# A change to a kernel

A Trainium2 kernel in Tile. Each change is traced through the code before it is run; then its result is given, and at the end why.

## The inputs

From the reference program:

~~~python
D_MODEL = 2048
BATCH = 1
SEQ = 256
DEPTH = 1
MIX_WIDTH = D_MODEL
DIFF_WIDTH = MIX_WIDTH // 2
MLA_WIDTH = MIX_WIDTH - DIFF_WIDTH
DH_DIFF = 64
DV_DIFF = 2 * DH_DIFF
H_DIFF = DIFF_WIDTH // DV_DIFF
QK_NOPE = 128
QK_ROPE = 64
QK_HEAD = QK_NOPE + QK_ROPE
V_MLA = 128
H_MLA = MLA_WIDTH // V_MLA
Q_LORA = 512
KV_LORA = 256
ROPE_THETA = 10000.0
D_FF = ((8 * D_MODEL + 3 * 256 - 1) // (3 * 256)) * 256
REL_BUCKETS = 32
REL_MAX_DIST = 128
Q_BLOCK = 128
EPS = 1e-6
Q_DIFF_COLS = H_DIFF * 2 * DH_DIFF
K_DIFF_COLS = H_DIFF * 2 * DH_DIFF
V_DIFF_COLS = H_DIFF * DV_DIFF
IN_COLS = Q_DIFF_COLS + K_DIFF_COLS + V_DIFF_COLS + Q_LORA + KV_LORA + QK_ROPE
CONV_WIDTH = D_MODEL // 2
CONV_K = 3
HEAD_DIM = 128
ATTN_WIDTH = D_MODEL // 2
N_HEADS = ATTN_WIDTH // HEAD_DIM
D_FF_2 = 4 * D_MODEL
BLOCK_Q = 128
SPLIT_SIZES = (CONV_WIDTH, CONV_WIDTH, CONV_WIDTH,
               ATTN_WIDTH, ATTN_WIDTH, ATTN_WIDTH,
               N_HEADS, D_MODEL, D_MODEL)
def setup_inputs(seed=0):
    out = dict(first_inputs(seed))
    for name, value in second_inputs(seed + 1).items():
        if name != "x":
            out[name + "_2"] = value
    return out
def setup_inputs(seed=0):
    import zlib
    import numpy as np
    out = dict(_drawn_inputs(seed))
    spreads = {}
    factors = {'g_norm1': 8.0,
     'g_q_diff': 8.0,
     'g_k_diff': 8.0,
     'lambda_vecs': 8.0,
     'g_subln': 8.0,
     'g_q_a': 8.0,
     'g_kv_a': 8.0,
     'g_q_mla': 8.0,
     'g_k_mla': 8.0,
     'g_norm2': 6.931,
     'g_mix_2': 3.077,
     'b_gate_2': 8.0,
     'g_mlp_2': 15.387,
     'g_final_2': 7.314,
     'b_f_2': 4.275}
    for name, (base, spread) in spreads.items():
        noise = np.random.default_rng([zlib.crc32(name.encode()), seed]).standard_normal(out[name].shape)
        drawn = base * np.exp(spread * noise) if base else spread * noise
        out[name] = __import__('jax').numpy.asarray(drawn.astype(out[name].dtype))
    for name, factor in factors.items():
        out[name] = (out[name] * factor).astype(out[name].dtype)
    return out
~~~

## The kernel

This version passes the check below. Parts that the changes do not touch are left out, as marked.

~~~python
import math
from collections import deque
from contextlib import ExitStack
import numpy as np
import concourse.bass as bass
import concourse.tile as tile
from concourse import mybir
F32 = mybir.dt.float32
F32R = mybir.dt.float32r
AF = mybir.ActivationFunctionType
ALU = mybir.AluOpType
AX = mybir.AxisListType
P = 128
S = 256
D = 2048
EPS = 1e-6
H = 8
LAMBDA_INIT = 0.8 - 0.6 * math.exp(-0.3 * 0)
# ... lines 19 to 28 stand in the diff
    cst[:, C_ID:C_ID + P] = np.eye(P)
    cst[:, C_TRI:C_TRI + P] = i[:, None] <= i[None, :]
    cst[:, C_ONE:C_ONE + P] = 1.0
    cst[:, C_CAUS:C_CAUS + P] = np.where(i[None, :] <= i[:, None], 0.0, -1e30)
    pos = np.arange(S, dtype=np.float32)
    inv = (np.float32(1.0) / np.float32(10000.0) ** (np.arange(0, 64, 2, dtype=np.float32) / np.float32(64)))
    ang = (pos[:, None] * inv.astype(np.float32)[None, :]).astype(np.float32)
# ... lines 36 to 47 left out
class Buffers:
    def __init__(self, pool, shape, n, name, dtype=F32):
        self.pool, self.shape, self.name, self.dtype = pool, shape, name, dtype
        self.q, self.at, self.low, self.count, self.closing = deque(range(n)), {}, n, 0, None
    def get(self, dtype=None):
        assert self.q, f"out of {self.name}"
        i = self.q.popleft()
        self.low = min(self.low, len(self.q))
        self.count += 1
        if not isinstance(i, int):
            self.at[id(i)] = i, i
            return i
        t = self.pool.tile(self.shape, dtype or self.dtype, name=f"{self.name}{i}_{self.count}", tag=f"{self.name}{i}")
        self.at[id(t)] = i, t
        return t
    def put(self, t):
        i = self.at.pop(id(t))[0]
        if self.closing and not isinstance(i, int):
            self.check()
        else:
            self.q.append(i)
    def lend(self, views):
        self.q.extend(views)
    def retire(self, then):
        self.q = deque(i for i in self.q if isinstance(i, int))
        self.closing = then
        self.check()
    def check(self):
        if self.closing and all(isinstance(i, int) for i, _ in self.at.values()):
            self.closing()
            self.closing = None
class Banks:
    def __init__(self, banks, name):
        self.q, self.name, self.low = deque(banks), name, len(banks)
    def get(self):
        assert self.q, f"out of {self.name}"
        v = self.q.popleft()
        self.low = min(self.low, len(self.q))
        return v
    def put(self, v):
        self.q.append(v)
class Task:
# ... lines 90 to 97 left out
    def drain(self):
        while not self.done:
            self.step()
class Chunk:
    def __init__(self, w, row, nkt, col, n, lhs, done, need=None, after=None):
        self.w, self.row, self.nkt, self.col, self.n = w, row, nkt, col, n
# ... lines 104 to 110 stand in the diff
        m = per(i)
        out += o[:m]
        o = o[m:]
        out.append(w)
    return out + o
class Kernel:
    def __init__(self, tc, I, out, ctx):
        self.tc, self.nc, self.I, self.out = tc, tc.nc, I, out
        pool = ctx.enter_context(tc.tile_pool(name="sb", bufs=1))
        psum = ctx.enter_context(tc.tile_pool(name="ps", bufs=1, space=bass.MemoryType.PSUM))
        dram = ctx.enter_context(tc.tile_pool(name="dr", bufs=1, space=bass.MemoryType.DRAM))
        self.pool, self.dram = pool, dram
# ... lines 123 to 129 stand in the diff
        self.tp = Banks(banks[4:6], "transpose banks")
        self.att = Banks(banks[6:8], "attention banks")
        self.cst = pool.tile([P, N_CST], F32, name="cst")
        self.ident = self.cst[:, C_ID:C_ID + P]
        self.ones = self.cst[:, C_ONE:C_ONE + P]
# ... lines 135 to 142 stand in the diff
        return self.pool.tile([P, n], F32, name=name or f"sm{self.small_n}")
    def task(self, gen):
        t = Task(gen)
        self.side.append(t)
        return t
    def tick(self):
        for t in list(self.side):
            t.step()
        self.side = [t for t in self.side if not t.done]
    def drain(self, *tasks):
        for t in tasks:
            t.drain()
    def mm(self, out, lhsT, rhs, start=True, stop=True):
        self.nc.tensor.matmul(out, lhsT, rhs, start=start, stop=stop)
    def tr(self, out, in_):
        n = in_.shape[0]
        self.nc.tensor.transpose(out, in_, self.cst[:n, C_ID:C_ID + n])
    def rsqrt(self, out, ss, n, scale=None):
        nc = self.nc
        w = out.shape[-1]
        k = 1.0 if scale is None else 1.0 / scale ** 2
        nc.vector.tensor_scalar(out, ss, k / n, k * EPS, op0=ALU.mult, op1=ALU.add)
        nc.gpsimd.tensor_tensor(out, out, self.mhalf[:, :w], op=ALU.pow)
    @staticmethod
    def actv(slot):
        return slot.rearrange("p (h k t) -> p h k t", h=2, k=4)
# ... lines 169 to 337 stand in the diff
        nc = self.nc
        if sec in (2, 5):
            bb = self.nats.get()
            self.row_bcast(bb, self.I["b_ada"], sec * D + k0 * P, 512)
        yield
        ps = self.att.get()
        if sec in (2, 5):
            self.mm(ps, self.ones, acc)
            nc.vector.tensor_tensor(self.gt(k0 // 4), ps, bb, op=ALU.add)
            self.nats.put(bb)
        else:
            for j in range(nkt):
                self.mm(ps[:, j:j + 1], acc[:, j * P:(j + 1) * P], self.ones[:, 0:1])
            b = self.colB[:, 16 * sec + k0:16 * sec + k0 + nkt]
            dst = self.mod[:, sec, k0:k0 + nkt]
            nc.vector.tensor_tensor(dst, ps[:, :nkt], b, op=ALU.add)
            if sec in (1, 4):
                gr = R_G1 if sec == 1 else R_G2
                nc.vector.scalar_tensor_tensor(dst, dst, 1.0, self.colA[:, gr + k0:gr + k0 + nkt],
# ... lines 357 to 362 stand in the diff
        nc = self.nc
        v = self.actv(slot)
        if scale is None:
            a, b = kts[0], kts[-1] + 1
            src = ps[:, :(b - a) * P].rearrange("p (k t) -> p k t", t=P)
            nc.scalar.copy(v[:, 0, a:b], src)
            nc.vector.tensor_tensor(v[:, 1, a:b], src, v[:, 0, a:b].bitcast(F32), op=ALU.subtract)
            return
        for i, kt in enumerate(kts):
            src = ps[:, i * P:(i + 1) * P]
            nc.scalar.activation(v[:, 0, kt], src, AF.Copy, scale=scale(kt))
            nc.vector.scalar_tensor_tensor(v[:, 1, kt], src, scale(kt), v[:, 0, kt].bitcast(F32),
                                           op0=ALU.mult, op1=ALU.subtract)
    def tr4(self, nat):
        ps = self.tp.get()
        for j in range(4):
            self.tr(ps[:, j * P:(j + 1) * P], nat[:, j * P:(j + 1) * P])
        return ps
    def nat_to_T(self, nat, slot, delay=1):
        for _ in range(delay):
            yield
        ps = self.tr4(nat)
        self.put_T(slot, ps)
        self.tp.put(ps)
    def sq_sum(self, src, out):
        j = self.nats.get()
        self.nc.scalar.activation(j[:, :src.shape[-1]], src, AF.Square, accum_out=out)
        self.nats.put(j)
    def norm(self, t, hT, gain=None, mod=None, prep=None):
        nc = self.nc
        ss, r = self.nss[:, t:t + 1], self.nr[:, t:t + 1]
        nc.vector.tensor_reduce(ss, self.ssp[:, t, :], axis=AX.X, op=ALU.add)
        self.rsqrt(r, ss, D)
        yield
        pend = []
        for c in range(5):
            if c < 4:
                xn = self.nats.get()
                xs = self.x[:, t, c * 512:(c + 1) * 512]
                if gain is not None:
# ... lines 403 to 405 left out
                pend.append(xn)
            if c > 0:
# ... lines 408 to 410 left out
                if mod is None:
                    self.put_T(slot, ps)
                else:
                    a, sh = mod
                    for j in range(4):
                        kt = 4 * (c - 1) + j
                        src, dst = ps[:, j * P:(j + 1) * P], xn[:, j * P:(j + 1) * P]
                        if j % 2:
                            nc.scalar.activation(dst, src, AF.Identity, scale=a[:, kt:kt + 1], bias=sh[:, kt:kt + 1])
                        else:
                            nc.vector.tensor_scalar(dst, src, a[:, kt:kt + 1], sh[:, kt:kt + 1], op0=ALU.mult, op1=ALU.add)
                    self.put_T(slot, xn)
                self.tp.put(ps)
                self.nats.put(xn)
            yield
    def start(self):
# ... lines 427 to 458 stand in the diff
        self.nss, self.nr = self.small(2, "nss"), self.small(2, "nr")
# ... lines 460 to 488 stand in the diff
            for c in range(4):
# ... lines 490 to 495 stand in the diff
            for t in range(2):
                xn = self.nats.get()
                nc.scalar.activation(xn, self.x[:, t, c * 512:(c + 1) * 512], AF.Copy, scale=self.nr[:, t:t + 1])
                ps = self.tr4(xn)
                nc.vector.tensor_copy(dst[:, :, t], ps.rearrange("p (k s) -> p k s", s=P))
                self.tp.put(ps)
                self.nats.put(xn)
            yield
    def tables(self):
        nc, I = self.nc, self.I
        hot, rel, flip = self.nats.get(), self.small(H, "rel"), self.nats.get()
        nc.gpsimd.dma_start(hot[:32, :], I["hot"])
        nc.gpsimd.dma_start(rel[:32], I["rel_bias"])
        nc.gpsimd.dma_start(flip[:, :256], I["flip"])
        gtail, lvs = flip[:, 256:384], self.nats.get()
        nc.gpsimd.dma_start(gtail[:, 0:64], I["g_q_mla"][0:1, P:192].broadcast_to([P, 64]))
# ... lines 512 to 519 stand in the diff
        self.att.put(ps)
        vec = self.dram.tile([H, 512], F32, name="vec")
        nc.gpsimd.dma_start(vec, hot[:H, :])
# ... lines 523 to 527 left out
        e2 = self.small(2, "e2")
        nc.vector.tensor_reduce(e2, pr.rearrange("p (a b) -> p a b", b=64), axis=AX.X, op=ALU.add)
        nc.scalar.activation(e2, e2, AF.Exp)
        nc.vector.scalar_tensor_tensor(self.lam, e2[:, 0:1], LAMBDA_INIT, e2[:, 1:2], op0=ALU.add, op1=ALU.subtract)
        self.nats.put(lvs)
        yield
        for t in range(2):
            cos, sin = flip[:, P + t * 64:P + t * 64 + 32], flip[:, P + t * 64 + 32:P + t * 64 + 64]
            for a in range(2):
                g1, g2 = gtail[:, a * 64:a * 64 + 32], gtail[:, a * 64 + 32:a * 64 + 64]
                nc.gpsimd.tensor_tensor(self.cg[:, a, t, 0:32], g1, cos, op=ALU.mult)
                nc.gpsimd.tensor_tensor(self.cg[:, a, t, 32:64], g2, cos, op=ALU.mult)
                nc.vector.scalar_tensor_tensor(self.sg[:, a, t, 0:32], g2, -1.0, sin, op0=ALU.mult, op1=ALU.mult)
                nc.gpsimd.tensor_tensor(self.sg[:, a, t, 32:64], g1, sin, op=ALU.mult)
        self.t5 = [self.slots.get() for _ in range(4)]
        hk = {}
        for h in range(H + 2):
# ... lines 545 to 547 left out
            if h > 1:
                g = h - 2
                ps = self.att.get()
                self.mm(ps[:, :384], flip[:, :P], hk[g][:, :384])
                nc.scalar.copy(self.t5[g // 2][:, (g % 2) * 384:(g % 2) * 384 + 384], ps[:, :384])
                self.att.put(ps)
                self.nats.put(hk[g])
            yield
        self.nats.put(flip)
    def t5_bias(self, h, t):
        o = (h % 2) * 384 + (P if t == 0 else 0)
# ... lines 559 to 565 stand in the diff
            self.h1[g] = [self.slots.get(F32R), self.slots.get(F32R)]
        for a in range(o, o + nkt, 2):
            h32 = self.nats.get()
            hv = h32.rearrange("p (k t s) -> p k t s", k=2, t=2)
            for j in range(2):
                kt = 4 * g + a + j
                nc.vector.tensor_scalar(h32[:, j * S:(j + 1) * S], src[:, a + j], self.mod[:, 1, kt:kt + 1],
                                        self.mod[:, 0, kt:kt + 1], op0=ALU.mult, op1=ALU.add)
            for t in range(2):
                v = self.actv(self.h1[g][t])
                nc.scalar.copy(v[:, 0, a:a + 2], hv[:, :, t])
                nc.vector.tensor_tensor(v[:, 1, a:a + 2], hv[:, :, t], v[:, 0, a:a + 2].bitcast(F32), op=ALU.subtract)
            self.nats.put(h32)
        if o + nkt == 4:
            self.slots.put(self.xnT[g])
    def phase_b(self):
        nc = self.nc
# ... lines 583 to 595 stand in the diff
                dst = self.proj[name][:, t * 512:t * 512 + n]
                if k0 == 0:
                    nc.scalar.copy(dst, ps)
                else:
                    nc.vector.tensor_tensor(dst, ps, dst, op=ALU.add)
                if k0 + nkt == 16:
                    self.proj_done(name, t)
            def after():
                if name == order[-1] and (k0 + nkt) % 4 == 0:
                    for s in self.h1[k0 // 4]:
                        self.slots.put(s)
            def lhs(t, kt):
# ... lines 608 to 614 stand in the diff
        elif t == 1 and name[0] in "qk":
            self.qk_tasks[name] = self.task(self.qk_norm(name))
        elif t == 1:
            self.v_done.add(name)
    def latent(self, name, t):
        nc = self.nc
        n, g, nk = (512, R_GQA, 4) if name == "cq" else (256, R_GKVA, 2)
        src = self.proj[name][:, t * 512:t * 512 + n]
        ss = self.lat[:, (0 if name == "cq" else 2) + t:(0 if name == "cq" else 2) + t + 1]
        self.sq_sum(src, ss)
        self.rsqrt(ss, ss, n)
        if name == "ckv":
            pe = self.proj[name][:, t * 512 + 256:t * 512 + 320]
# ... lines 628 to 632 left out
            nc.gpsimd.tensor_tensor(kp, kp, tmp[:, 0:64], op=ALU.add)
            self.nats.put(tmp)
        yield
        xn = self.nats.get()
        nc.scalar.activation(xn[:, :n], src, AF.Copy, scale=ss)
        yield
        ps = self.tp.get()
        for j in range(nk):
            self.tr(ps[:, j * P:(j + 1) * P], xn[:, j * P:(j + 1) * P])
        if name == "cq":
            slot = self.cqT[t] = self.slots.get(F32R)
            self.put_T(slot, ps, lambda kt: self.colA[:, g + kt:g + kt + 1])
        else:
            if t == 0:
                self.ckvT = self.slots.get(F32R)
            self.put_T(self.ckvT, ps, lambda kt: self.colA[:, g + kt % 2:g + kt % 2 + 1], kts=range(2 * t, 2 * t + 2))
        self.tp.put(ps)
        self.nats.put(xn)
        if t == 1:
            self.slots.put(self.proj[name])
    def qk_norm(self, name):
# ... lines 654 to 656 left out
        for t in range(2):
            src = self.proj[name][:, t * 512:(t + 1) * 512]
            sq = self.nats.get()
            nc.gpsimd.tensor_tensor(sq, src, src, op=ALU.mult)
            nc.vector.tensor_reduce(ss[:, t * 8:t * 8 + 8], sq.rearrange("p (a b) -> p a b", b=64), axis=AX.X, op=ALU.add)
            self.nats.put(sq)
        self.rsqrt(ss, ss, 64, scale=0.125 if name[0] == "q" else None)
        yield
        yield
        if name[0] == "k":
            for t in range(2):
                src = self.proj[name][:, t * 512:(t + 1) * 512].rearrange("p (a b) -> p a b", b=64)
                nc.vector.tensor_tensor(src, src, ss[:, t * 8:t * 8 + 8].unsqueeze(2).broadcast_to([P, 8, 64]), op=ALU.mult)
    def pipe(self, items, every=1):
        live, k, nxt = [], 0, 0
        while nxt < len(items) or live:
            if nxt < len(items) and items[nxt][2](items[nxt][3]) and len(self.nats.q) >= 3:
                live.append((k, items[nxt], {}))
# ... lines 675 to 685 left out
        ps = self.tp.get()
        for i, src in enumerate(pairs):
# ... lines 688 to 690 left out
        ps = self.tp.get()
# ... lines 692 to 696 left out
        ps = self.att.get()
# ... lines 698 to 701 left out
        ps = self.tp.get()
# ... lines 703 to 867 left out
    def phase_c(self):
        nc, I = self.nc, self.I
# ... lines 870 to 887 left out
        def need(t):
            self.drain(*self.latent_tasks)
# ... lines 890 to 909 left out
        c1 = []
        for pr in range(4):
            c1 += mk_q(pr).raws() + mk_kv(pr).raws()
        def mk_o(half, n):
            src = [self.aT, self.bT][half]
            def lhs(t, kt):
                v = self.actv(src[t, kt // 4])
                return v[:, 0, kt % 4], v[:, 1, kt % 4]
# ... lines 918 to 923 left out
            def need(t):
                if half:
                    self.drain(self.attention)
# ... lines 927 to 929 left out
        c2 = [r for n in range(4) for r in mk_o(0, n).raws()]
        c3 = [r for n in range(4) for r in mk_o(1, n).raws()]
# ... lines 932 to 944 left out
    def run_attention(self):
        items = [(h, t) for h in range(H) for t in range(2)]
# ... lines 947 to 954 left out
        return self.task(self.pipe([(d, range(9), d_ready, it) for it in items]
                                   + [(m, range(6), m_ready, it) for it in items]))
    def hT_lhs(self, hT):
        def lhs(t, kt):
            v = self.actv(hT[t, kt // 4])
            return v[:, 0, kt % 4], v[:, 1, kt % 4]
# ... lines 961 to 964 left out
    def ffn(self, hT, need, up, ups, d_ff, w_down, gate, last_after):
# ... lines 966 to 975 left out
        def downs(cs, last):
            def lhs(t, kt):
                v = self.actv(uT[t, cs[0] + kt // 4])
                return v[:, 0, kt % 4], v[:, 1, kt % 4]
            def need_u(t):
                self.drain(*[self.utask[t, c] for c in cs])
# ... lines 982 to 996 left out
        items = []
# ... lines 998 to 1003 left out
    def ffn1(self, hT, need):
        nc, I = self.nc, self.I
        lhs = self.hT_lhs(hT)
# ... lines 1007 to 1024 left out
    def ffn2(self, hT, need):
        nc, I = self.nc, self.I
        lhs = self.hT_lhs(hT)
# ... lines 1028 to 1038 left out
    def mixer(self, hT, need):
        nc, I = self.nc, self.I
        W = I["w_in_2"]
        lhs = self.hT_lhs(hT)
# ... lines 1043 to 1047 left out
        items = []
        def qk_chunk(i):
            nm = ("q", "k")[i // 2] + str(i % 2)
# ... lines 1051 to 1055 left out
        def v_chunk(i):
            def done(t, ps):
                a = i * 344
                while a < (i + 1) * 344:
                    b = min((i + 1) * 344, (a // 512 + 1) * 512)
                    src = ps[:, a - i * 344:b - i * 344]
                    if a < 1024:
                        nm = f"v{a // 512}"
# ... lines 1064 to 1079 left out
        for j in range(2):
# ... lines 1081 to 1094 left out
            def cb_after(st=st, j=j):
                st["task"].drain()
# ... lines 1097 to 1110 left out
        for n in range(4):
# ... lines 1112 to 1137 left out
            def co_need(t):
                self.drain(*self.conv_tasks)
# ... lines 1140 to 1149 left out
            def ao_need(t):
                self.fox.drain()
# ... lines 1152 to 1163 left out
        def m_lhs(t, kt):
            if kt % 4 == 0:
                self.mT_tasks[t, kt // 4].drain()
# ... lines 1167 to 1222 left out
        ps = self.att.get()
# ... lines 1224 to 1231 left out
    def fox_stages(self):
# ... lines 1233 to 1238 left out
        def s0(it, st):
# ... lines 1240 to 1245 left out
            self.tp.put(ps)
            ps = self.att.get()
            self.mm(ps[:, :S], self.lf[:, 0, h:h + 1].broadcast_to([P, P]), tri1, stop=False)
            self.mm(ps[:, P:S], self.lf[:, 1, h:h + 1].broadcast_to([P, P]), self.tri, start=False)
            dd = self.nats.get()
            caus = self.cst[:, C_CAUS:C_CAUS + P]
            nc.vector.tensor_scalar(dd[:, P:S], ps[:, :P], -1.0, self.cnat[:, 1, h:h + 1], op0=ALU.mult, op1=ALU.add)
            for t in range(2):
                nc.vector.scalar_tensor_tensor(dd[:, 2 * t * P:2 * t * P + P], caus, self.cnat[:, t, h:h + 1],
                                               ps[:, t * P:t * P + P], op0=ALU.add, op1=ALU.subtract)
            self.att.put(ps)
            self.dqk[h] = (qk, dd)
        def s1(it, st):
# ... lines 1259 to 1261 left out
            ps = self.att.get()
            self.mm(ps[:, :n], qk[:, t * P:(t + 1) * P], qk[:, S:S + n])
            L = dd[:, 0:P] if t == 0 else dd[:, P:P + S]
            nc.vector.scalar_tensor_tensor(L, ps[:, :n], P ** -0.5, L, op0=ALU.mult, op1=ALU.add)
            self.att.put(ps)
# ... lines 1267 to 1277 left out
        def s4(it, st):
# ... lines 1279 to 1282 left out
            self.att.put(ps)
            if t and h % 4 == 3:
                for nm in "qkv":
                    self.slots.put(qkv[f"{nm}{h // 4}"])
# ... lines 1287 to 1292 left out
    def final_norm(self, t, gains):
        nc = self.nc
        ss, r = self.nss[:, t:t + 1], self.nr[:, t:t + 1]
        nc.vector.tensor_reduce(ss, self.ssp[:, t, :], axis=AX.X, op=ALU.add)
# ... lines 1297 to 1301 left out
        yield
    def load_gain(self, name):
        s = [self.slots.get(), self.slots.get()]
        src = self.I[name]
        for i in range(2):
            self.row_bcast(s[i], src, i * 1024, 1024)
# ... lines 1308 to 1319 stand in the diff
        c1, c2, c3 = self.phase_c()
# ... lines 1321 to 1329 stand in the diff
            norms[2, t].drain()
        def need3(t):
            norms[3, t].drain()
        def need4(t):
# ... lines 1334 to 1340 stand in the diff
            self.add(its)
        self.pos = 0
        self.pump()
        self.run(b_items[0])
        self.run(b_items[1])
        self.t5_task = self.task(self.tables())
        for its in b_items[2:-1]:
            self.run(its)
# ... lines 1349 to 1360 stand in the diff
        self.free_gt()
# ... lines 1362 to 1386 stand in the diff
    def on_last(self, items, f):
        ch = [it for it in items if it[0] == "w"][-1][1]
        old = ch.done
# ... lines 1390 to 1392 left out
        ch.done = done
# ... lines 1394 to 1401 left out
_INS = ["x", "c", "rel_bias", "w_ada", "b_ada", "g_norm1", "w_in", "g_q_diff", "g_k_diff", "lambda_vecs", "g_subln",
        "g_q_a", "w_q_b", "g_kv_a", "w_kv_b", "g_q_mla", "g_k_mla", "w_out", "g_norm2", "w_gate", "w_up", "w_down",
        "g_mix_2", "w_in_2", "b_f_2", "b_gate_2", "conv_w_2", "w_conv_out_2", "w_attn_out_2", "w_mix_out_2",
        "g_mlp_2", "w_ff1_2", "w_ff2_2", "g_final_2"]
def kernel(**inputs):
# ... lines 1407 to 1413 left out
    data = {name: _np.ascontiguousarray(inputs[name]) for name in _INS}
    data.update(shape_constants())
    for name, a in data.items():
        if name in _LAYERED:
            a = a.reshape(a.shape[1:])
        elif a.ndim == 1:
            a = a.reshape(1, -1)
        arrays[f"in_{name}_dram"] = a
        args[name] = nc.dram_tensor(f"in_{name}_dram", a.shape, _mybir.dt.from_np(a.dtype), kind="ExternalInput").ap()
    out = nc.dram_tensor("out_0_dram", (1, S, D), F32, kind="ExternalOutput").ap()
# ... lines 1424 to 1427 left out
~~~

## The check

Each version is built for the chip and then run in the instruction-level simulator with its race detector on. The run must end, and the outputs must be finite and agree with the reference within bounds. A version can fail by a data race, a semaphore race, a deadlock, NaN or inf, wrong values, a read of memory that it has not written, or a refusal by the build. The simulator fills memory that was never written with NaN and refuses most reads of bytes that still belong to an earlier tile. Tile gives a tile its slot at its first write; tiles of one tag take their slots in the order in which the code first writes them, while other ready work may be reordered; a deadlock over slots is found when the kernel is built.

## Change 1, to the kernel above

~~~diff
--- before.py
+++ after.py
@@ -19,10 +19,11 @@
 D_FF = 5632
 D_FF2 = 8192
 C_ID, C_TRI, C_ONE, C_CAUS, N_CST = 0, 128, 256, 384, 512
-R_C, R_G1, R_G2, R_GQA, R_GKVA, R_CONV, R_GQD, R_GKD, R_GSUB, R_GQM, R_GKM, N_ROWS = (
-    0, 16, 32, 48, 52, 54, 78, 79, 80, 81, 82, 83)
+R_G2, R_GQA, R_GKVA, R_CONV, R_GQD, R_GKD, R_GSUB, R_GQM, R_GKM, N_ROWS = (
+    0, 16, 20, 22, 46, 47, 48, 49, 50, 51)
+R_G1 = 64
 KG = [(0, 2), (2, 2), (4, 4), (8, 4), (12, 4)]
-N_SLOT, N_NAT, N_RING = 20, 7, 11
+N_SLOT, N_NAT, N_RAW, N_UNIT = 20, 7, 8, 7
 def shape_constants():
     cst = np.zeros((P, N_CST), np.float32)
     i = np.arange(P)
@@ -104,7 +105,7 @@
         self.lhs, self.done, self.need, self.after = lhs, done, need, after
         self.ps = [None, None]
     def raws(self):
-        return [("w", self, k, min(4, self.nkt - k)) for k in range(0, self.nkt, 4)]
+        return [("w", self, k) for k in range(0, self.nkt, 2)]
 def weave(ws, others, per):
     out, o = [], list(others)
     for i, w in enumerate(ws):
@@ -123,7 +124,8 @@
         self.x = pool.tile([P, 2, D], F32, name="x_res")
         self.slots = Buffers(pool, [P, 1024], N_SLOT, "slot")
         self.nats = Buffers(pool, [P, 512], N_NAT, "nat")
-        self.ring = Buffers(pool, [P, 2048], N_RING, "ring")
+        self.rawb = Buffers(pool, [P, 1024], N_RAW, "raw")
+        self.unitb = Buffers(pool, [P, 2048], N_UNIT, "unit", F32R)
         banks = [psum.tile([P, 512], F32, name=f"bank{i}") for i in range(8)]
         self.acc = Banks(banks[:3], "acc")
         self.adab = Banks(banks[3:4], "ada bank")
@@ -135,8 +137,8 @@
         self.tri = self.cst[:, C_TRI:C_TRI + P]
         self.side = []
         self.items, self.passed = [], deque()
-        self.n_dma = self.n_split = self.raws_live = self.units_live = 0
-        self.R, self.NB, self.early = 6, 4, False
+        self.n_dma = self.n_split = self.units_live = self.n_units = self.n_done = 0
+        self.NB, self.lead = 4, 1
         self.small_n = 0
     def small(self, n, name=None):
         self.small_n += 1
@@ -169,169 +171,129 @@
     def row_bcast(self, dst, ap2d, col, n):
         self.nc.gpsimd.dma_start(dst, ap2d[0:1, col:col + n].broadcast_to([P, n]))
     def add(self, items):
-        for it in items:
-            idx = len(self.items)
-            d = {"kind": it[0], "it": it, "buf": None, "units": [], "split": 0}
-            self.items.append(d)
-            if it[0] == "w":
-                _, ch, k, nk = it
-                for o in range(0, nk, 2):
-                    u = {"item": d, "off": o, "nk": min(2, nk - o), "ch": ch, "kt": k + o, "buf": None}
-                    d["units"].append(u)
-        return items
+        self.items += [{"it": it, "kind": it[0], "raw": None, "buf": None} for it in items]
     def pump(self):
         nc = self.nc
         while True:
             moved = False
-            while self.raws_live < self.R and self.n_dma < len(self.items) and self.ring.q:
+            while self.n_dma < len(self.items) and self.rawb.q:
                 d = self.items[self.n_dma]
-                d["buf"] = self.ring.get()
-                raw = d["buf"]
+                d["rawb"] = self.rawb.get()
                 if d["kind"] == "w":
-                    _, ch, k, nk = d["it"]
-                    w, row, col, n = ch.w, ch.row + k * P, ch.col, ch.n
+                    _, ch, k = d["it"]
+                    w, row, col, n, nk = ch.w, ch.row + k * P, ch.col, ch.n, 2
                 else:
                     _, sec, k0, nkt, r = d["it"]
-                    n = nkt * P
-                    nk = 2048 // n
+                    n, nk = nkt * P, 8 // nkt
                     w, row, col = self.I["w_ada"], r * nk * P, sec * D + k0 * P
-                d["raw"] = raw[:, :nk * n].rearrange("p (k n) -> p k n", n=n)
+                d["raw"] = d["rawb"][:, :nk * n].rearrange("p (k n) -> p k n", n=n)
                 nc.sync.dma_start(d["raw"], w[row:row + nk * P, col:col + n].rearrange("(k p) n -> p k n", p=P))
                 self.n_dma += 1
-                self.raws_live += 1
                 moved = True
-            while self.n_split < len(self.items):
+            while self.n_split < self.n_dma:
                 d = self.items[self.n_split]
-                if d["buf"] is None:
+                if d["kind"] == "a":
+                    self.passed.append((self.n_units, d))
+                elif self.units_live >= self.NB or not self.unitb.q:
                     break
-                if d["kind"] == "a":
-                    self.passed.append(d)
-                    if self.early:
-                        self.use_passed()
-                    self.n_split += 1
-                    moved = True
-                    continue
-                if self.units_live >= self.NB or not self.ring.q:
-                    break
-                u = d["units"][d["split"]]
-                d["split"] += 1
-                n, nk = u["ch"].n, u["nk"]
-                u["buf"] = self.ring.get(F32R)
-                v = u["buf"][:, :2 * nk * n].rearrange("p (h k n) -> p h k n", h=2, n=n)
-                u["v"] = v
-                src = d["raw"][:, u["off"]:u["off"] + nk]
-                nc.scalar.copy(v[:, 0], src)
-                nc.vector.tensor_tensor(v[:, 1], src, v[:, 0].bitcast(F32), op=ALU.subtract)
-                self.units_live += 1
-                if u is d["units"][-1]:
-                    self.n_split += 1
-                    self.ring.put(d["buf"])
-                    self.raws_live -= 1
+                else:
+                    n = d["it"][1].n
+                    d["buf"] = self.unitb.get()
+                    v = d["v"] = d["buf"][:, :4 * n].rearrange("p (h k n) -> p h k n", h=2, n=n)
+                    nc.scalar.copy(v[:, 0], d["raw"])
+                    nc.vector.tensor_tensor(v[:, 1], d["raw"], v[:, 0].bitcast(F32), op=ALU.subtract)
+                    self.units_live += 1
+                    self.n_units += 1
+                    self.rawb.put(d["rawb"])
+                self.n_split += 1
                 moved = True
             if not moved:
                 return
     def use_passed(self):
-        while self.passed:
-            self.ada_item(self.passed.popleft())
-    def unit_mm(self, u, t):
-        ch = u["ch"]
-        if u["kt"] == 0:
+        while self.passed and self.passed[0][0] <= self.n_done + self.lead:
+            self.ada_item(self.passed.popleft()[1])
+    def unit_mm(self, d, t):
+        _, ch, k = d["it"]
+        if k == 0:
             if ch.need:
                 ch.need(t)
             ch.ps[t] = self.acc.get()
         ps = ch.ps[t][:, :ch.n]
-        v = u["v"]
-        for i in range(u["nk"]):
-            kt = u["kt"] + i
-            hi, lo = ch.lhs(t, kt)
-            self.mm(ps, hi, v[:, 0, i], start=kt == 0, stop=False)
+        v = d["v"]
+        for i in range(2):
+            hi, lo = ch.lhs(t, k + i)
+            self.mm(ps, hi, v[:, 0, i], start=k + i == 0, stop=False)
             self.mm(ps, hi, v[:, 1, i], start=False, stop=False)
-            self.mm(ps, lo, v[:, 0, i], start=False, stop=kt == ch.nkt - 1)
-        if u["kt"] + u["nk"] == ch.nkt:
+            self.mm(ps, lo, v[:, 0, i], start=False, stop=k + i == ch.nkt - 1)
+        if k + 2 == ch.nkt:
             ch.done(t, ps)
             self.acc.put(ch.ps[t])
             if t == 1 and ch.after:
                 ch.after()
+        if t == 1:
+            self.unitb.put(d["buf"])
+            self.units_live -= 1
+            self.n_done += 1
+    def between(self):
+        self.pump()
+        self.use_passed()
+        self.pump()
+        self.tick()
     def run(self, items, head=0, tail=0):
-        steps = []
-        first = None
-        for it in items:
-            d = self.items[self.pos]
-            assert d["it"] is it
-            self.pos += 1
-            if d["kind"] == "a":
-                steps.append(("a", d))
-            else:
-                steps += [("u", u) for u in d["units"]]
-        n = len(steps)
-        blocks = []
-        i = 0
+        steps = self.items[self.pos:self.pos + len(items)]
+        assert all(d["it"] is it for d, it in zip(steps, items))
+        self.pos += len(items)
+        i, n = 0, len(steps)
         while i < n:
-            if i < head:
-                j = min(head, n)
-            elif i >= n - tail:
-                j = n
-            else:
-                j = i + 1
-            blocks.append(steps[i:j])
-            i = j
-        for b in blocks:
+            j = min(head, n) if i < head else n if i >= n - tail else i + 1
+            us = [d for d in steps[i:j] if d["kind"] == "w"]
             self.pump()
-            us = [s for s in b if s[0] == "u"]
             if len(us) > 1:
                 for t in range(2):
-                    for _, u in us:
-                        assert u["buf"] is not None
-                        self.unit_mm(u, t)
-                        if t == 1:
-                            self.release(u)
-                        self.pump()
-                        self.tick()
+                    for d in us:
+                        self.unit_mm(d, t)
+                        self.between()
             else:
-                for _, u in us:
-                    self.unit_mm(u, 0)
-                    self.unit_mm(u, 1)
-                    self.release(u)
-                    self.pump()
-                    self.tick()
-            for k, d in b:
-                if k == "a":
-                    while d in self.passed:
-                        self.ada_item(self.passed.popleft())
-                    self.pump()
-                    self.tick()
-    def release(self, u):
-        self.ring.put(u["buf"])
-        self.units_live -= 1
+                for d in us:
+                    self.unit_mm(d, 0)
+                    self.unit_mm(d, 1)
+                self.between()
+            i = j
+        self.use_passed()
     def ada_item(self, d):
         _, sec, k0, nkt, r = d["it"]
         nc = self.nc
-        raw, n = d["raw"], nkt * P
-        nk = 2048 // n
+        n, nk = nkt * P, 8 // nkt
+        kts = [(r * nk + j, d["raw"][:, j]) for j in range(nk)]
         last = (r + 1) * nk == 16
         if sec == 5:
             if r == 0:
                 self.gacc = self.nats.get()
             acc = self.gacc
-            for j in range(nk):
-                c = self.cpad[:, nk * r + j, 0:1]
-                if r == 0 and j == 0:
-                    nc.vector.tensor_scalar(acc, raw[:, j], c, None, op0=ALU.mult)
+            for kt, w in kts:
+                c = self.cpad[:, kt, 0:1]
+                if kt == 0:
+                    nc.vector.tensor_scalar(acc, w, c, None, op0=ALU.mult)
                 else:
-                    nc.vector.scalar_tensor_tensor(acc, raw[:, j], c, acc, op0=ALU.mult, op1=ALU.add)
+                    nc.vector.scalar_tensor_tensor(acc, w, c, acc, op0=ALU.mult, op1=ALU.add)
+            self.rawb.put(d["rawb"])
         else:
-            if r == 0:
+            self.ada_wait.append(d)
+            self.ada_kts += kts
+            if len(self.ada_kts) < 4:
+                return
+            if self.ada_kts[0][0] == 0:
                 self.aps = self.adab.get()
-            for j in range(nk):
-                kt = nk * r + j
-                q = 32 * (j % 4)
-                self.mm(self.aps[q:q + 32, :n], self.cpad[:, kt, :], raw[:, j], start=kt < 4, stop=kt >= 12)
+            for kt, w in self.ada_kts:
+                q = 32 * (kt % 4)
+                self.mm(self.aps[q:q + 32, :n], self.cpad[:, kt, :], w, start=kt < 4, stop=kt >= 12)
+            for e in self.ada_wait:
+                self.rawb.put(e["rawb"])
+            self.ada_wait, self.ada_kts = [], []
             if last:
                 acc = self.nats.get()
                 nc.scalar.copy(acc[:, :n], self.aps[:, :n])
                 self.adab.put(self.aps)
-        self.ring.put(d["buf"])
-        self.raws_live -= 1
         if last:
             self.ada_tasks[sec, k0] = self.task(self.ada_end(sec, k0, nkt, acc))
     def ada_end(self, sec, k0, nkt, acc):
@@ -357,6 +319,8 @@
                                                op0=ALU.add, op1=ALU.mult)
         self.att.put(ps)
         self.nats.put(acc)
+        if sec == 0:
+            self.make_h(k0, nkt)
     def gt(self, n):
         return self.gts[n // 2][:, (n % 2) * 512:(n % 2) * 512 + 512]
     def put_T(self, slot, ps, scale=None, kts=range(4), joint=True):
@@ -427,32 +391,36 @@
         nc, I = self.nc, self.I
         self.mhalf = self.small(32, "mhalf")
         self.cpad = self.pool.tile([P, 16, 32], F32, name="cpad")
-        rowA, rowB = self.nats.get(), self.nats.get()
-        nc.scalar.dma_start(rowA[0:16, :P], I["c"].rearrange("o (r p) -> (o r) p", p=P))
+        rowB = self.nats.get()
+        def rows(dma, t, r, name):
+            src = I[name]
+            while len(src.shape) > 2:
+                src = src.rearrange("a b c -> (a b) c")
+            src = src.rearrange("o (r p) -> (o r) p", p=P)
+            dma(t[r:r + src.shape[0], :P], src)
+        rows(nc.scalar.dma_start, rowB, 0, "c")
         nc.sync.dma_start(self.cst, I["cst"])
         for t in range(2):
             nc.sync.dma_start(self.x[:, t], I["x"][0, t * P:(t + 1) * P, :])
         nc.vector.memset(self.cpad, 0.0)
         nc.vector.memset(self.mhalf, -0.5)
-        def rows(r, name):
-            src = I[name]
-            while len(src.shape) > 2:
-                src = src.rearrange("a b c -> (a b) c")
-            src = src.rearrange("o (r p) -> (o r) p", p=P)
-            nc.gpsimd.dma_start(rowA[r:r + src.shape[0], :P], src)
-        rows(R_G1, "g_norm1")
-        nc.gpsimd.dma_start(rowB[0:96, :P], I["b_ada"].rearrange("o (r p) -> (o r) p", p=P))
-        rows(R_G2, "g_norm2")
-        rows(R_GQA, "g_q_a")
-        rows(R_GKVA, "g_kv_a")
-        rows(R_CONV, "conv_w_2")
-        rows(R_GSUB, "g_subln")
+        rowC = self.nats.get()
+        rows(nc.scalar.dma_start, rowC, 96, "g_norm1")
+        nc.scalar.dma_start(rowC[0:96, :P], I["b_ada"].rearrange("o (r p) -> (o r) p", p=P))
+        rowA = self.nats.get()
+        dma = nc.gpsimd.dma_start
+        rows(dma, rowA, R_G2, "g_norm2")
+        rows(dma, rowA, R_GQA, "g_q_a")
+        rows(dma, rowA, R_GKVA, "g_kv_a")
+        rows(dma, rowA, R_CONV, "conv_w_2")
+        rows(dma, rowA, R_GSUB, "g_subln")
         for c in range(2):
-            nc.gpsimd.dma_start(rowA[R_GQD:R_GQD + 1, c * 64:c * 64 + 64], I["g_q_diff"])
-            nc.gpsimd.dma_start(rowA[R_GKD:R_GKD + 1, c * 64:c * 64 + 64], I["g_k_diff"])
-        nc.gpsimd.dma_start(rowA[R_GQM:R_GQM + 1, :P], I["g_q_mla"][:, 0:P])
-        nc.gpsimd.dma_start(rowA[R_GKM:R_GKM + 1, :P], I["g_k_mla"][:, 0:P])
-        self.colA, self.colB = self.small(N_ROWS, "colA"), self.small(96, "colB")
+            dma(rowA[R_GQD:R_GQD + 1, c * 64:c * 64 + 64], I["g_q_diff"])
+            dma(rowA[R_GKD:R_GKD + 1, c * 64:c * 64 + 64], I["g_k_diff"])
+        dma(rowA[R_GQM:R_GQM + 1, :P], I["g_q_mla"][:, 0:P])
+        dma(rowA[R_GKM:R_GKM + 1, :P], I["g_k_mla"][:, 0:P])
+        self.colA = self.small(R_G1 + 16, "colA")
+        self.colB = self.small(96, "colB")
         self.gqk, self.gsub = self.small(2, "gqk"), self.small(1, "gsub")
         self.mod = self.pool.tile([P, 5, 16], F32, name="mod")
         self.ssp = self.pool.tile([P, 2, 4], F32, name="ssp")
@@ -460,29 +428,26 @@
         self.bf, self.lam = self.small(H, "bf"), self.small(1, "lam")
         self.cg = self.pool.tile([P, 2, 2, 64], F32, name="cg")
         self.sg = self.pool.tile([P, 2, 2, 64], F32, name="sg")
-        self.ada_tasks = {}
+        self.ada_tasks, self.ada_wait, self.ada_kts = {}, [], []
         ps = self.tp.get()
-        self.tr(ps[:, :16], rowA[:16, :P])
+        self.tr(ps[:, :16], rowB[:16, :P])
         nc.scalar.activation(self.cpad[:, :, 0], ps[:, :16], AF.Silu)
         self.tp.put(ps)
-        self.x_task = self.task(self.x_norm())
-        self.col_task = self.task(self.columns(rowA, rowB))
-    def columns(self, rowA, rowB):
-        nc = self.nc
-        yield
+        self.nats.put(rowB)
+        self.rowA = rowA
+        self.x_task = self.task(self.x_norm(rowC))
+    def columns(self):
+        nc = self.nc
         ps = self.tp.get()
-        self.tr(ps[:, :N_ROWS], rowA[:N_ROWS, :P])
-        self.tr(ps[:, P:P + 96], rowB[:96, :P])
-        nc.vector.tensor_copy(self.colA, ps[:, :N_ROWS])
-        nc.vector.tensor_copy(self.colB, ps[:, P:P + 96])
+        self.tr(ps[:, :N_ROWS], self.rowA[:N_ROWS, :P])
+        A = self.colA
+        nc.vector.tensor_copy(A[:, :N_ROWS], ps[:, :N_ROWS])
         self.tp.put(ps)
-        self.nats.put(rowA)
-        self.nats.put(rowB)
-        A = self.colA
+        self.nats.put(self.rowA)
         nc.vector.tensor_tensor(self.gqk[:, 0:1], A[:, R_GQD:R_GQD + 1], A[:, R_GKD:R_GKD + 1], op=ALU.mult)
         nc.vector.tensor_tensor(self.gqk[:, 1:2], A[:, R_GQM:R_GQM + 1], A[:, R_GKM:R_GKM + 1], op=ALU.mult)
         nc.vector.tensor_scalar(self.gsub, A[:, R_GSUB:R_GSUB + 1], 1.0 - LAMBDA_INIT, None, op0=ALU.mult)
-    def x_norm(self):
+    def x_norm(self, rowC):
         nc = self.nc
         self.xnT = [self.slots.get() for _ in range(4)]
         for t in range(2):
@@ -490,6 +455,14 @@
                 self.sq_sum(self.x[:, t, c * 512:(c + 1) * 512], self.ssp[:, t, c:c + 1])
             nc.vector.tensor_reduce(self.nss[:, t:t + 1], self.ssp[:, t, :], axis=AX.X, op=ALU.add)
             self.rsqrt(self.nr[:, t:t + 1], self.nss[:, t:t + 1], D)
+        for _ in range(3):
+            yield
+        ps = self.tp.get()
+        self.tr(ps[:, :112], rowC[:112, :P])
+        nc.vector.tensor_copy(self.colB, ps[:, :96])
+        nc.vector.tensor_copy(self.colA[:, R_G1:R_G1 + 16], ps[:, 96:112])
+        self.tp.put(ps)
+        self.nats.put(rowC)
         yield
         for c in range(4):
             dst = self.xnT[c].rearrange("p (k t s) -> p k t s", k=4, t=2)
@@ -512,8 +485,10 @@
         nc.gpsimd.dma_start(gtail[:, 64:128], I["g_k_mla"][0:1, P:192].broadcast_to([P, 64]))
         nc.gpsimd.dma_start(lvs[:, :256], I["lambda_vecs"].rearrange("o a b -> o (a b)").broadcast_to([P, 256]))
         nc.gpsimd.dma_start(self.bf, I["b_f_2"].broadcast_to([P, H]))
-        for _ in range(2):
+        for _ in range(6):
             yield
+        self.columns()
+        yield
         ps = self.att.get()
         self.mm(ps[:H, :], rel[:32, :H], hot[:32, :])
         nc.scalar.copy(hot[:H, :], ps[:H, :])
@@ -559,7 +534,7 @@
         return self.t5[h // 2][:, o:o + S]
     def make_h(self, k0, nkt):
         nc = self.nc
-        self.drain(self.x_task, self.col_task, self.ada_tasks[0, k0], self.ada_tasks[1, k0])
+        self.drain(self.x_task, self.ada_tasks[1, k0])
         g, o = k0 // 4, k0 % 4
         src = self.xnT[g].rearrange("p (k s) -> p k s", k=4)
         if o == 0:
@@ -583,13 +558,11 @@
         cols = {"q0": (0, 512), "q1": (512, 512), "k0": (1024, 512), "k1": (1536, 512), "v0": (2048, 512),
                 "v1": (2560, 512), "cq": (3072, 512), "ckv": (3584, 320)}
         order = ["cq", "ckv", "k0", "q0", "v0", "k1", "q1", "v1"]
-        self.proj, self.h1, made = {}, {}, set()
+        self.proj, self.h1 = {}, {}
         def mk(k0, nkt, name):
             col, n = cols[name]
             def need(t):
-                if k0 not in made:
-                    made.add(k0)
-                    self.make_h(k0, nkt)
+                self.ada_tasks[0, k0].drain()
             def done(t, ps):
                 if name not in self.proj:
                     self.proj[name] = self.slots.get()
@@ -608,7 +581,7 @@
                 v = self.actv(self.h1[k0 // 4][t])
                 return v[:, 0, k0 % 4 + kt], v[:, 1, k0 % 4 + kt]
             return Chunk(self.I["w_in"], k0 * P, nkt, col, n, lhs, done, need, after)
-        return [[mk(k0, nkt, nm).raws()[0] for nm in order] for k0, nkt in KG]
+        return [[r for nm in order for r in mk(k0, nkt, nm).raws()] for k0, nkt in KG]
     def proj_done(self, name, t):
         if name in ("cq", "ckv"):
             self.latent_tasks.append(self.task(self.latent(name, t)))
@@ -1308,12 +1281,12 @@
         return s, (lambda c: s[c // 2][:, (c % 2) * 512:(c % 2) * 512 + 512])
     def build(self):
         L = 6
-        held = [self.ring.get() for _ in range(2)]
-        self.nats.lend([r[:, i * 512:(i + 1) * 512] for r in held for i in range(4)])
-        self.R, self.NB = 5, 4
+        held = [self.unitb.get(F32) for _ in range(3)]
+        self.nats.lend([r[:, i * 512:(i + 1) * 512] for r in held[:2] for i in range(4)])
+        self.rawb.lend([held[2][:, i * 1024:(i + 1) * 1024] for i in range(2)])
         self.start()
         def ada(sec, k0, nkt):
-            return [("a", sec, k0, nkt, r) for r in range(nkt)]
+            return [("a", sec, k0, nkt, r) for r in range(2 * nkt)]
         def pair(a, b, g):
             return ada(a, 4 * g, 4) + ada(b, 4 * g, 4)
         gb = self.phase_b()
@@ -1321,9 +1294,9 @@
         mods = [ada(1, k0, nkt) + ada(0, k0, nkt) for k0, nkt in KG] + [ada(2, 0, 4) + ada(2, 4, 4)]
         b_items = [mods[0]] + [weave(w, m, lambda i: 1) for w, m in zip(gb, mods[1:])]
         rest = ada(2, 8, 4) + ada(2, 12, 4) + [i for g in range(4) for i in pair(4, 3, g)]
-        c1_items = weave(c1, rest[:16], lambda i: 2)
-        c2_items = weave(c2, rest[16:32], lambda i: 2)
-        c3_items = weave(c3, rest[32:], lambda i: 2)
+        c1_items = weave(c1, rest[:32], lambda i: 3)
+        c2_items = weave(c2, rest[32:64], lambda i: 2)
+        c3_items = weave(c3, rest[64:], lambda i: 2)
         h2, h3, h4 = {}, {}, {}
         norms = {}
         def need2(t):
@@ -1334,7 +1307,7 @@
             norms[4, t].drain()
         f1, sizes = self.ffn1(h2, need2)
         g2 = [i for g in range(4) for i in ada(5, 4 * g, 4)]
-        f1_items = weave(f1, g2, lambda i: 1 if i > 5 and i % 2 else 0)
+        f1_items = weave(f1, g2, lambda i: 1 if i > 11 and i % 2 else 0)
         z_items, mix_items = self.mixer(h3, need3)
         f2_items, _ = self.ffn2(h4, need4)
         for its in b_items + [c1_items, c2_items, c3_items, f1_items, z_items, mix_items, f2_items]:
@@ -1349,12 +1322,11 @@
         self.gts = [self.slots.get(), self.slots.get()]
         self.attention = self.run_attention()
         self.run(b_items[-1])
-        self.early = True
-        self.use_passed()
         self.run(c1_items)
         self.run(c2_items)
-        self.nats.retire(lambda: [self.ring.put(r) for r in held])
-        self.R, self.NB = 3, 7
+        self.nats.retire(lambda: [self.unitb.put(r) for r in held[:2]])
+        self.rawb.retire(lambda: self.unitb.put(held[2]))
+        self.NB = 7
         self.on_last(c3_items, lambda t: norms.__setitem__((2, t), self.task(self.norm(t, h2, mod=(self.mod[:, 4], self.mod[:, 3])))))
         self.run(c3_items, 0, L)
         self.acc.put(self.adab.get())
@@ -1362,25 +1334,25 @@
         self.gts = [self.slots.get(), self.slots.get()]
         gm = {}
         self.on_last(f1_items, lambda t: norms.__setitem__((3, t), self.task(self.norm(t, h3, gain=gm["f"]))))
-        n_last = len(f1_items) - 8
+        n_last = len(f1_items) - 16
         self.run(f1_items[:n_last], L, 0)
         gm["s"], gm["f"] = self.load_gain("g_mix_2")
         self.run(f1_items[n_last:], 0, L)
-        self.run(z_items[:8], L, 0)
+        self.run(z_items[:16], L, 0)
         self.free_slots(gm["s"])
-        self.run(z_items[8:])
+        self.run(z_items[16:])
         gm["s"], gm["f"] = self.load_gain("g_mlp_2")
         self.on_last(mix_items, lambda t: norms.__setitem__((4, t), self.task(self.norm(t, h4, gain=gm["f"]))))
         self.run(mix_items, 0, L)
-        self.run(f2_items[:8], L, 0)
+        self.run(f2_items[:16], L, 0)
         self.free_slots(gm["s"])
-        n_last = len(f2_items) - 8
-        self.run(f2_items[8:n_last])
+        n_last = len(f2_items) - 16
+        self.run(f2_items[16:n_last])
         gs, gf = self.load_gain("g_final_2")
         self.on_last(f2_items, lambda t: norms.__setitem__((5, t), self.task(self.final_norm(t, gf))))
         self.run(f2_items[n_last:], 0, L)
         self.drain(norms[5, 0], norms[5, 1])
-        self.lows = {q.name: q.low for q in (self.slots, self.nats, self.ring, self.acc, self.tp, self.att)}
+        self.lows = {q.name: q.low for q in (self.slots, self.nats, self.rawb, self.unitb, self.acc, self.tp, self.att)}
     def free_slots(self, s):
         for v in s:
             self.slots.put(v)
~~~

### Trace

1. The hunks in order:
 - Constants: `colA` rows renumbered, `R_C` gone, `R_G1 = 64`; N_RING becomes N_RAW 8 and N_UNIT 7.
 - `raws`: items of two k-tiles.
 - Pools: `ring` split into `rawb` [P,1024] and `unitb` [P,2048].
 - Counters: `lead` replaces `R` and `early`.
 - `add`, `pump`, `use_passed`, `unit_mm`, `run`, `ada_item`: rewritten over the two pools, with `between()` as the tick.
 - `ada_end`: section 0 calls `make_h`.
 - `start`: tiles rowB (c), rowC (b_ada, g_norm1) and rowA (the rest); `columns` is no longer a task.
 - `x_norm`: three yields, then the writes of `colB` and of `colA[:, 64:80]`.
 - `tables`: six yields, then `columns()`.
 - `make_h`, `phase_b`, `build`: need lists, weave rates, lending and tails.

2. Row numbering. g_norm2 takes rows 0..15, g_q_a 16..19, g_kv_a 20..21, conv 22..45, then 46, 47, 48, 49, 50, which gives N_ROWS = 51. `colA` is `R_G1 + 16` = 80 wide, so columns 64..79 are in range and 51..63 are unused. rowC takes b_ada in partitions 0..95 and g_norm1 in 96..111; `self.tr(ps[:, :112], rowC[:112, :P])` reads exactly those. The layout agrees with itself.

3. Space. Old ring: 11 × 8 KiB = 88 KiB per partition. New: 8 × 4 KiB + 7 × 8 KiB = 88 KiB. `colA` goes from 83 to 80 columns. No growth.

4. Shapes of the ada items. With nkt = 2, `nk = 8 // nkt` = 4 and n = 256, so 4 × 256 = 1024 fills one raw buffer; `range(2 * nkt)` gives r = 0..3, and `last` holds at (3+1)*4 = 16. With nkt = 4, nk = 2, n = 512, r = 0..7; two items are gathered in `ada_kts` before four matmuls go to q = 0, 32, 64, 96. kt runs 0..15 in both cases, `start=kt < 4` covers each quadrant once, and each quadrant is its own `has_written` region by the Trainium skill's PSUM page. Sound.

5. Lending. `held` takes three of the seven unit buffers as F32, leaving four, which equals NB = 4. Two give eight [P,512] views to `nats`, the third gives two [P,1024] views to `rawb`. So `rawb.q` has ten entries at the first pump.

6. The first pump, by hand. The item list opens with b_items[0] = mods[0] = ada(1,0,2) + ada(0,0,2), which is eight "a" items, indices 0..7. Then `weave(w, m, lambda i: 1)` gives index 8 = a, 9 = w, 10 = a, 11 = w. Ten raws are loaded: items 0..9. The split loop appends items 0..7 and 8 to `passed` with n_units = 0, then splits item 9, n_units = 1. Its raw is freed, item 10 is loaded and passed with count 1.

7. The first trip of `run(b_items[0])`. head = tail = 0, n = 8, so i = 0, j = 1, and `us` is empty. The else branch calls `self.between()`: pump, `use_passed`, pump, tick. `use_passed` loops `while self.passed and self.passed[0][0] <= self.n_done + self.lead`; with n_done = 0 and lead = 1 the test is 0 <= 1 for items 0..8 and 1 <= 1 for item 10. All eight items of b_items[0] are therefore consumed in this single trip, before any tick. Item 3 (sec 1, r = 3) is last: `acc` is copied out, the bank returned, and `self.ada_tasks[1, 0]` appended to `side`. Item 7 does the same for `[0, 0]`. Now `side` = [x_task, ada(1,0), ada(0,0)].

8. Question: is `colB` written before ada_end(1,0) reads it? Writers are only the lines in `x_norm`: `nc.vector.tensor_copy(self.colB, ps[:, :96])` and `nc.vector.tensor_copy(self.colA[:, R_G1:R_G1 + 16], ps[:, 96:112])`. They come after `for _ in range(3): yield`. No tick runs in `start` or between `self.pos = 0` and `self.run(b_items[0])`. The body of `Task.step` is left out; it is taken as one advance to the next yield, as its use in `drain` and `tick` suggests.
 - Tick 1: x_task does its sums and stops at yield 1. ada(1,0), section 1, skips the bias load and stops at its one `yield`. ada(0,0) stops at its own.
 - Tick 2 (item 1's trip): x_task goes to yield 2. ada(1,0) resumes: `ps = self.att.get()`, two column matmuls, `b = self.colB[:, 16 * sec + k0:16 * sec + k0 + nkt]` = colB[:, 16:18], then `nc.vector.tensor_tensor(dst, ps[:, :nkt], b, op=ALU.add)`, then `scalar_tensor_tensor` with `self.colA[:, gr + k0:gr + k0 + nkt]` = colA[:, 64:66].
 - The writes would come on tick 4 of x_task's own schedule.

9. Could a drain bring x_task forward? In tick 2 the third task, ada(0,0), does reach `self.make_h(k0, nkt)`, whose `self.drain(self.x_task, ...)` runs x_task to its end and writes `colB`. It stands after ada(1,0) in `side`, so ada(1,0)'s reads are already in the program. `x_task` is otherwise drained only in that same `make_h`. `ada_item` drains nothing. Lines of `phase_c` are left out, but its visible drains sit inside `need` closures called only at a unit.

10. The old order for contrast. One "a" item was consumed per tick, and `columns` had one yield: with two items of section 1, the task ada(1,0) was born before tick 2 and read on tick 3, while `columns` wrote on tick 2. The removed `self.col_task` also stood in `make_h`. In the new code nothing replaces that order for section 1's end.

11. Consequence. The tracker draws a dependency from a later read to an earlier write. Here the reads of colB[:, 16:18] and colA[:, 64:66] are emitted first, and the later copy becomes a write after read. No reordering can put the write in front. `colB` and `colA` are plain `small` tiles with no earlier write: `start` only allocates them, and `columns()` writes colA[:, :51] later, in `tables`. So bytes never written are read by the first section-1 end.

12. Remaining places. `columns()` runs in `tables` after seven ticks, begun after b_items[1]; `latent` needs R_GQA only once k0 + nkt = 16, in the last group, so the other columns are in time. rowA stays held until then and is written whole for rows 0..50. `gqk` and `gsub` are formed in the same call. The retire callbacks return `held[:2]` and `held[2]` separately, each known in `unitb.at`. `self.unitb.put(d["buf"])` comes after the t = 1 matmuls in both branches of `run`. In the single-unit trips `need` drains ada(0,k0), whose end makes h. None of these fails in the lines shown.

13. Weighing. The read of `colB`/`colA` on the second tick is fixed by emission order and holds on every schedule; it precedes all other uses of `mod`. NaN in `mod[:, 1]` would follow from it, but the read itself is met first. A builder refusal or stall over a tile whose first access is a read is less likely. The forecast is a failure by reading memory that was never written.

Verdict before the run: it reads memory that it has not written, or goes out of bounds (chance of passing: 6 in 100).

### Result

The version read memory that it had not written, or went out of bounds.

~~~text
RuntimeError: Attempt to read data for sbuf tensor colB_103 (id: 17) accessed memory that's uninitialized
~~~

## Trying a fix

Step 8 of the trace found this fault. `colB_103` in the message is `self.colB`, read by the end of section 1 at `k0` 0. The repair must emit both `colB` and `colA[:, 64:80]` before tick 2; dropping the three yields in `x_norm` puts both on tick 1.

~~~diff
--- before.py
+++ after.py
@@ -456,6 +456,4 @@
             nc.vector.tensor_reduce(self.nss[:, t:t + 1], self.ssp[:, t, :], axis=AX.X, op=ALU.add)
             self.rsqrt(self.nr[:, t:t + 1], self.nss[:, t:t + 1], D)
-        for _ in range(3):
-            yield
         ps = self.tp.get()
         self.tr(ps[:, :112], rowC[:112, :P])
~~~

`x_task` stands in `side`, so tick 1 now emits both copies, and every section-1 end resumes on tick 2 or later. The transpose takes one bank of `tp` and returns it at once, and `rowC` is freed earlier, so no count or space total grows. The remaining risk is a second fault that this read hid, in the slot counts of the earlier `make_h`, the lending or the left-out lines; the printed lines show none. Chance of passing: 85 in 100.

The patched version passed the check.

The run confirms that the new emission order passes the whole check; the patched version was not run on a chip. It cures the fault: both copies are emitted before any section 1 end resumes. It gives up the three-yield delay of the `rowC` transpose, a small part of the change. The try's demand that both copies come before tick 2 is stricter than needed: `x_task` steps ahead of the section 1 end, so with one of the three yields kept the copies would come on tick 2 and still be emitted before the read (not run). The order still rests on the tick count: `x_task` emits both copies on tick 1, and the first section 1 end reads on tick 2. `columns()` likewise rests on its yields before `latent` and the section 4 ends read `colA`; a drain there would state that order.

## Why change 1 failed

The deciding rule is the code's emission order: a read emitted before the only write cannot be moved behind it. It comes from how dependencies are drawn, each access against those emitted earlier. Before the change, one ada item per trip and the single yield of `columns` kept the write ahead.

A chip would be harmed too: by the code it would add stale SBUF bytes into `mod[:, 1]`, the modulation scale (not run).

The trace in hindsight. Steps 7 and 8 decided it, and both counts recompute. Step 9 rightly closes the `make_h` drain, and step 10's contrast holds against the old code. One count slips: step 12 puts `columns()` after seven ticks, but six yields stand before it, so it runs on the seventh; nothing turned on this. Step 8 rested on the left-out body of `Task.step`, and step 9 on the left-out lines of `phase_c`, which it named; the message bears out the reading. The result also settles step 13's doubt about a builder refusal or stall: the build went through and the simulator met the read. The patched version passed, so this fault hid no second one that the check finds.

To carry over. When a change lets several work items run in one trip of a tick-driven scheduler, or adds yields before a setup write, recount on which tick each consumer task reads, and see that the write is emitted before that read, on an earlier tick, by a task that steps earlier in the same tick, or through an explicit drain of the writer.
